# A change to a kernel

A Trainium2 kernel in Tile. Each change is traced through the code before it is run; then its result is given, and at the end why.

## The inputs

From the reference program:

~~~python
D_MODEL = 1024
BATCH = 1
SEQ = 256
DEPTH = 2
DN_HEADS = 8
DN_HEAD_DIM = 128
DN_WIDTH = DN_HEADS * DN_HEAD_DIM
DN_CONV = 4
DN_CHUNK = 64
SWA_Q_HEADS = 16
SWA_KV_HEADS = 2
SWA_HEAD_DIM = 64
SWA_GROUP = SWA_Q_HEADS // SWA_KV_HEADS
SWA_WIDTH = SWA_Q_HEADS * SWA_HEAD_DIM
SWA_KV_WIDTH = SWA_KV_HEADS * SWA_HEAD_DIM
WINDOW = 128
SWA_BLOCK = 128
ROPE_THETA = 500000.0
ROPE_DIM = SWA_HEAD_DIM // 4
D_FF = 2816
FFN_CONV = 3
EPS = 1e-6
IN_SIZES = (3 * DN_WIDTH, DN_WIDTH, DN_HEADS, DN_HEADS, SWA_WIDTH, SWA_KV_WIDTH, SWA_KV_WIDTH, D_MODEL, D_MODEL)
IN_TOTAL = 4 * DN_WIDTH + 2 * DN_HEADS + SWA_WIDTH + 2 * SWA_KV_WIDTH + 2 * D_MODEL
kernel_name = "hybrid_gdn_swa_sink_convffn_adaln"
~~~

The reference program's inputs, by name, type and shape:

~~~text
x: float32 [1, 256, 1024]
c: float32 [1, 1024]
positions: int32 [1, 256]
w_ada: float32 [2, 1024, 6144]
b_ada: float32 [2, 6144]
norm_mix: float32 [2, 1024]
w_in: float32 [2, 1024, 7440]
dn_conv: float32 [2, 4, 3072]
dn_a_log: float32 [2, 8]
dn_dt_bias: float32 [2, 8]
dn_norm: float32 [2, 128]
w_dn_out: float32 [2, 1024, 1024]
swa_q_norm: float32 [2, 64]
swa_k_norm: float32 [2, 64]
swa_sinks: float32 [2, 16]
w_swa_out: float32 [2, 1024, 1024]
w_o: float32 [2, 1024, 1024]
norm_ffn: float32 [2, 1024]
w_up: float32 [2, 1024, 5632]
ffn_conv: float32 [2, 3, 2816]
ffn_conv_b: float32 [2, 2816]
w_down: float32 [2, 2816, 1024]
~~~

## The kernel

This version passes the check below. Parts that the changes do not touch are left out, as marked.

~~~python
import numpy as np
import concourse.bass as bass
from concourse import mybir
F32 = mybir.dt.float32
F32R = mybir.dt.float32r
I32 = mybir.dt.int32
AF = mybir.ActivationFunctionType
ALU = mybir.AluOpType
AX = mybir.AxisListType
PSUM = bass.MemoryType.PSUM
P = 128
T = 256
D = 1024
KT = D // P
NL = 2
H = 8
FF = 2816
FT = FF // P
EPS = 1e-6
NEG = -1e30
NQ4 = 7
NCR = 2
BLOCK = 0.35
POST = (3.6, 3.2)
SOLVE8 = (18.0, 15.0)
SLOW = 1.5
UNITS = ((0, 1, 10, 11), (0, 10, 1, 11))
ZPOS = ((2, 4, 5, 8, 9, 10), (1, 2, 4, 6, 10, 11))
AHEAD = 1000
HPC = (4000, 4000)
ADC = ((2, 3, 2, 2), (3, 1, 3, 2))
GST = (1, 2)
FST = (4, 4)
FSN = ((1, 1), (1, 1))
HPN = 20000
HPE = (500, 2000)
LAST = 2
HPV = (5000, 30000)
GAPS = (16, 0)
SAQ = 448
NEAR = ((64, 128, 0, 192, 32, 96, 160, 224, 80), (64, 128, 48, 112, 16, 144, 176, 208, 240))
NEAR2 = (((64, 128), (128, 64), (64, 192), (192, 64), (64, 0), (0, 64)),
         ((128, 192), (128, 128), (96, 96), (64, 96), (96, 64), (0, 128)))
START = "A0 W0 W1 W2 A1 C0 C1 A2 W3 W4 W5 A3 C2 C3 A4 W6 W7 W8 A5 C4 R C5 A6 W9 W10 W11 A7 P C6 C7"
PC = {}
_o = 0
for _n, _w in (("b_ada", 48), ("nmix", 8), ("nffn", 8), ("conv", 96), ("fconv", 66), ("fbias", 22),
               ("dnn", 1), ("alog", 8), ("dtb", 8), ("qn", 64), ("kn", 64), ("sink", 16)):
    PC[_n] = (_o, _o + _w)
    _o += _w
NPAR = _o
CC = {}
_o = 0
for _n, _w in (("ident", 128), ("ones_d", 1), ("inv", 8), ("ones_h", 1), ("triu", 128), ("tril1", 128),
               ("triu1", 128), ("bid", 8), ("blk", 4), ("nblk", 4), ("neven", 1), ("one", 1)):
    CC[_n] = (_o, _o + _w)
    _o += _w
NCST = _o
DSPLIT = ((0, 8), (8, 16), (16, 22))
TWO_PI = 6.283185307179586
def _consts():
    c = np.zeros((P, NCST), np.float32)
    def put(n, v):
        c[:, CC[n][0]:CC[n][1]] = v
    i = np.arange(P)
    r, q = i[:, None], i[None, :]
    put("ident", r == q)
    put("ones_d", 1.0 / D)
    put("ones_h", 1.0 / P)
    put("triu", r <= q)
    put("tril1", r > q)
    put("triu1", r < q)
    k8 = ((r // 8) % 4 == np.arange(4)[None, :]).astype(np.float32)
    put("blk", k8)
    put("nblk", -k8)
    put("neven", np.where((r // 16) % 2 == 0, -1.0, 0.0))
    put("bid", (i[:, None] % 8) == np.arange(8)[None, :])
    put("inv", np.power(np.float32(500000.0), -np.arange(8, dtype=np.float32) / np.float32(8))[None, :])
    put("one", 1.0)
    return c
def trunk(tc, xT, cvec, pos, wada, wsa, wbig, wdn, par, cst, out):
    nc = tc.nc
    V, A, G, PE = nc.vector, nc.scalar, nc.gpsimd, nc.tensor
    from contextlib import ExitStack
    es = ExitStack()
    def pool(name, bufs, **kw):
        return es.enter_context(tc.tile_pool(name=name, bufs=bufs, **kw))
    cp = pool("const", 1)
    rawp = pool("wraw", 5)
    pool("gapw", 1).tile([P, GAPS[0]], F32, name="gap", tag="gapw")
    whp = pool("wh", 4)
    wlp = pool("wl", 4)
    pool("gapr", 1).tile([P, GAPS[1]], F32, name="gap", tag="gapr")
    big = pool("big", 1)
    wk = pool("wk", 2)
    sm = pool("sm", 1)
    accp = pool("acc", 3, space=PSUM)
    dnp = pool("dnps", 3, space=PSUM)
    atp = pool("atps", 2, space=PSUM)
    def acc(w=T, name="acc"):
        return accp.tile([P, w], F32, name=name, tag="acc")
    def ps(shape, name="ps"):
        return dnp.tile([P] + list(shape), F32, name=name, tag="dn")
    def pat(shape, name="pat"):
        return atp.tile([P] + list(shape), F32, name=name, tag="at")
    def bd(ap, pos_, n):
        shp = list(ap.shape)
        shp[pos_] = n
        return ap.broadcast_to(shp)
    def bc(ap, pos_, n):
        return bd(ap.unsqueeze(pos_), pos_, n)
    def after(ins, other):
        tc.add_manual_dep(ins.ins, other.ins.name, mybir.DependencyInfo(
            mybir.DependencyClass.NoSync, mybir.DependencyReason.DATA), reason="order")
        return ins
    ct = cp.tile([P, NCST], F32, name="ct")
    pt = cp.tile([P, NL, NPAR], F32, name="pt")
    cact = cp.tile([P, D], F32, name="cact")
    x = cp.tile([P, KT, T], F32, name="x")
    post = cp.tile([P, 2], I32, name="post")
    with tc.high_priority(offset=2 * HPN):
        for i in range(4):
            nc.sync.dma_start(x[:, 2 * i:2 * i + 2], xT[:, 2 * i:2 * i + 2])
        nc.scalar.dma_start(post, pos)
        e = CC["inv"][1]
        nc.scalar.dma_start(ct[:, 0:e], cst[:, 0:e])
        ep = PC["nffn"][1]
        nc.scalar.dma_start(pt[:, 0, 0:ep], par[:, 0, 0:ep])
        order = {"Q": nc.sync.dma_start(cact, cvec)}
    def queued(dma):
        order["Q"] = after(dma, order["Q"])
    def in_order(ins, engine="V"):
        return after(ins, order[engine])
    def load_rest():
        queued(nc.sync.dma_start(ct[:, e:], cst[:, e:]))
        queued(nc.sync.dma_start(pt[:, 0, ep:], par[:, 0, ep:]))
        queued(nc.sync.dma_start(pt[:, 1], par[:, 1]))
    def C(n, lo=0, hi=None):
        a, b = CC[n]
        return ct[:, a + lo:(b if hi is None else a + hi)]
    def PR(l, n, lo=0, hi=None):
        a, b = PC[n]
        return pt[:, l, a + lo:(b if hi is None else a + hi)]
    plan = []
    for l in range(NL):
        lead = 4 if l else 0
        plan += [(wbig[l, i], 1024) for i in range(lead)]
        plan += [(wsa[l, i], 864) for i in range(12)]
        plan += [(wbig[l, i], 1024) for i in range(lead, 116)]
        plan += [(wdn[l, f][:, a * P:b * P], (b - a) * P) for f in range(8) for a, b in DSPLIT]
    got = {}
    state = {"n": 0}
    LOOK = 3
    def load_chunk(i):
        src, n = plan[i]
        raw = rawp.tile([P, n], F32, name="raw", tag="raw")
        dma = nc.sync.dma_start(raw, src)
        if i < 12:
            queued(dma)
        got[i] = raw
    def past(i):
        l, c = divmod(i, 152)
        if 84 <= c < 128:
            s, n = divmod(c - 84, 5)
            b = (NEAR[l][s],) * 2 if n else (72, 72)
        elif c >= 128:
            s, n = divmod(c - 128, 4)
            b = NEAR2[l][s] if n else (72, 72)
        else:
            b = (64, 64)
        return b[0] // 4, b[1] // 4
    def split_chunk(i):
        raw, n = got[i], plan[i][1]
        oh, ol = past(i)
        h = whp.tile([P, 1088], F32R, name="wH", tag="wH")[:, oh:oh + 1024]
        lo = wlp.tile([P, 1088], F32R, name="wL", tag="wL")[:, ol:ol + 1024]
        if n == 864:
            h, lo = [t[:, 32:32 + 2 * SAQ].rearrange("p (k n) -> p k n", k=2)[:, :, 0:432] for t in (h, lo)]
            raw = raw.rearrange("p (k n) -> p k n", k=2)
        else:
            h, lo = h[:, 0:n], lo[:, 0:n]
        A.copy(h, raw)
        got[i] = (h, lo)
        V.tensor_tensor(lo, raw, h.bitcast(F32), ALU.subtract)
    nextc = {"i": 0}
    def weights():
        i = nextc["i"]
        nextc["i"] += 1
        while state["n"] < min(len(plan), i + 1 + LOOK):
            with tc.high_priority(offset=AHEAD):
                load_chunk(state["n"])
                split_chunk(state["n"])
            state["n"] += 1
        return got.pop(i)
    flow = {"t": 0.0, "live": [], "slow": 1.0}
    class Job:
        def __init__(self, gen):
            self.gen, self.at, self.done = gen, flow["t"], False
        def step(self):
            try:
                cost, wait = next(self.gen)
                flow["t"] += cost
                self.at = flow["t"] + wait * flow["slow"]
            except StopIteration:
                self.done = True
                flow["live"].remove(self)
    def spawn(gen, wait=0.0):
        job = Job(gen)
        job.at += wait
        flow["live"].append(job)
        return job
    def tick(us):
        flow["t"] += us
        due = [job for job in flow["live"] if job.at <= flow["t"]]
        while due:
            job = min(due, key=lambda job: job.at)
            due.remove(job)
            at = flow["t"]
            job.step()
            if flow["t"] > at:
                break
    def finish(job):
        while not job.done:
            finish_one()
    def finish_one():
        j = min(flow["live"], key=lambda j: j.at)
        flow["t"] = max(flow["t"], j.at)
        j.step()
    class Up:
        def __init__(self, engine, offset):
            self.engine, self.offset = engine, offset
        def __getattr__(self, name):
            def op(*args, **kw):
                with tc.high_priority(offset=self.offset):
                    return getattr(self.engine, name)(*args, **kw)
            return op
    def mm3(o, wh, wl, ah, al, first, last):
        PE.matmul(o, wh, ah, start=first, stop=False)
        PE.matmul(o, wh, al, start=False, stop=False)
        PE.matmul(o, wl, ah, start=False, stop=last)
    def proj(ah, al, w=T, alt=False):
        wh, wl = weights()
        wh = wh.rearrange("p (k n) -> p k n", n=P)
        wl = wl.rearrange("p (k n) -> p k n", n=P)
        p_ = ps([w], name="acc2") if alt else acc(w)
        for kt in range(KT):
            mm3(p_, wh[:, kt], wl[:, kt], ah(kt), al(kt), kt == 0, kt == KT - 1)
            tick(BLOCK)
        return p_
    mod = [cp.tile([P, 48], F32, name=f"mod{l}") for l in range(NL)]
    modp = [cp.tile([P, 48], F32, name=f"modp{l}") for l in range(NL)]
    order["A"] = A.activation(cact, cact, AF.Silu)
    def early():
        return big.tile([P, D], F32, name="early", tag="q4", bufs=NQ4)
    first = {}
    def ada_load(f):
        with tc.high_priority(offset=AHEAD):
            first[f] = early(), early()
            for g in (1, 0):
                queued(nc.sync.dma_start(first[f][g], wada[0, g * 8 + f]))
    def ada_first(f):
        with tc.high_priority(offset=HPN):
            for g in (1, 0):
                c, m = g * 8 + f, mod[0][:, g * 8 + f:g * 8 + f + 1]
                order["V"] = after(ada_dot(0, c, first[f][g]), order["V"])
                if g == 0 and "low" in order:
                    order["V"] = in_order(order.pop("low")())
                done.add((0, g, f))
                in_order(A.activation(m, modp[0][:, c:c + 1], AF.Identity, bias=PR(0, "b_ada", c, c + 1)), "A")
                if g == 1:
                    w = PR(0, "nmix", f, f + 1)
                    A.activation(a1[0][:, f:f + 1], m, AF.Identity, scale=w, bias=w)
    def ada_dot(l, f, raw):
        return V.scalar_tensor_tensor(raw, raw, 1.0, cact, op0=ALU.mult, op1=ALU.mult, accum_out=modp[l][:, f:f + 1])
    def ada_fetch(l, f):
        raw = rawp.tile([P, D], F32, name="raw", tag="raw")
        with tc.high_priority(offset=AHEAD):
            nc.sync.dma_start(raw, wada[l, f])
        return raw
    a1 = [cp.tile([P, 8], F32, name=f"a1_{l}") for l in range(NL)]
    a2 = [cp.tile([P, 8], F32, name=f"a2_{l}") for l in range(NL)]
    gt1h = [cp.tile([P, 8], F32, name=f"gt1h_{l}") for l in range(NL)]
    done = set()
    def need(l, g, lo, hi):
        assert all((l, g, i) in done for i in range(lo, hi)), (l, g, lo, hi)
    def ada_cols(l, g, lo, hi):
        done.update((l, g, i) for i in range(lo, hi))
        s = slice(g * 8 + lo, g * 8 + hi)
        V.tensor_tensor(mod[l][:, s], modp[l][:, s], PR(l, "b_ada", g * 8 + lo, g * 8 + hi), ALU.add)
        if g == 1:
            V.scalar_tensor_tensor(a1[l][:, lo:hi], mod[l][:, s], 1.0, PR(l, "nmix", lo, hi), op0=ALU.add, op1=ALU.mult)
        if g == 4:
            V.scalar_tensor_tensor(a2[l][:, lo:hi], mod[l][:, s], 1.0, PR(l, "nffn", lo, hi), op0=ALU.add, op1=ALU.mult)
        if g == 2:
            V.tensor_scalar(gt1h[l][:, lo:hi], mod[l][:, s], 0.5, None, op0=ALU.mult)
    adaq, adaf = [], []
    behind = {}
    def ada_push(l, groups):
        for g in groups:
            adaq.extend((l, g, f) for f in range(8))
    def ada_step(n=1):
        for _ in range(n):
            while adaq and len(adaf) < 2:
                l, g, f = adaq.pop(0)
                adaf.append((l, g, f, ada_fetch(l, g * 8 + f)))
            if adaf:
                l, g, f, raw = adaf.pop(0)
                dot = ada_dot(l, g * 8 + f, raw)
                if behind:
                    after(dot, behind["op"])
                if f % 4 == 3:
                    ada_cols(l, g, f - 3, f + 1)
    def seed(r, v, V):
        V.tensor_scalar(r.bitcast(I32), v.bitcast(I32), -0.5, 1597463007.0, op0=ALU.mult, op1=ALU.add)
    newton = {}
    def rsq_small(v, shape, name, V=V):
        r = sm.tile([P] + shape, F32, name=name)
        t = sm.tile([P] + shape, F32, name=name + "_t")
        seed(r, v, V)
        for _ in range(3):
            V.tensor_tensor(t, r, r, ALU.mult)
            V.scalar_tensor_tensor(t, t, -0.5, v, op0=ALU.mult, op1=ALU.mult)
            last = V.scalar_tensor_tensor(r, t, 1.5, r, op0=ALU.add, op1=ALU.mult)
        newton["last"] = last
        return r
    def t1(name):
        return wk.tile([P, T], F32, name=name, tag="t1", bufs=4)
    def d1(name):
        return wk.tile([P, T], F32, name=name, tag="d1", bufs=4)
    def d2(name, shape=(4, P)):
        return wk.tile([P] + list(shape), F32, name=name, tag="d2", bufs=3)
    def at2(name, shape=(4, P)):
        return wk.tile([P] + list(shape), F32, name=name, tag="at2", bufs=5)
    ssq = {}
    def ssq_add(kt):
        if kt == 0:
            s = wk.tile([P, T], F32, name="ssq", tag="k2", bufs=1)
            A.activation(s, x[:, 0], AF.Square)
            ssq["t"] = s
        else:
            q = t1("sqx")
            A.activation(q, x[:, kt], AF.Square)
            V.tensor_tensor(ssq["t"], ssq["t"], q, ALU.add)
    class Raw:
        def __init__(self, a, sh):
            self.a, self.sh = a, sh
            self.h = big.tile([P, KT, T + 32], F32R, name="xH", tag="s10")
            self.l = big.tile([P, KT, T + 32], F32R, name="xL", tag="s6")
        def tile(self, kt):
            h, c = self.h[:, kt, 0:T], self.a[:, kt:kt + 1]
            A.activation(h, x[:, kt], AF.Identity, scale=c)
            V.scalar_tensor_tensor(self.l[:, kt, 0:T], x[:, kt], c, h.bitcast(F32), op0=ALU.mult, op1=ALU.subtract)
            h, c = self.h[:, kt, T:T + 2], bd(self.sh[:, kt:kt + 1], 1, 2)
            A.copy(h, c)
            V.tensor_tensor(self.l[:, kt, T:T + 2], c, h.bitcast(F32), ALU.subtract)
        def proj(self, r, scale=1.0, alt=False):
            p_ = proj(lambda kt: self.h[:, kt, 0:T + 2], lambda kt: self.l[:, kt, 0:T + 2], T + 2, alt)
            with tc.high_priority(offset=HPN):
                t = t1("pr")
                V.tensor_tensor(t, p_[:, 0:T], r, ALU.mult)
                c = sm.tile([P, 1], F32, name="pc", bufs=3)
                A.activation(c, p_[:, T:T + 1], AF.Identity, scale=scale)
            return t, c
    class Norm:
        def __init__(self, a, sh):
            self.a, self.sh = a, sh
            pv = ps([2], name="ps_ms")
            for tb in range(2):
                self.first = PE.matmul(pv[:, tb:tb + 1], ssq["t"][:, tb * P:tb * P + P], C("ones_d"),
                                       start=True, stop=True)
            vx = sm.tile([P, 2], F32, name="vx")
            V.tensor_scalar(vx, pv, EPS, None, op0=ALU.add)
            rx = rsq_small(vx, [2], "rx")
            self.last = newton["last"]
            pr = ps([T], name="ps_rx")
            for tb in range(2):
                PE.transpose(pr[:, tb * P:tb * P + P], bd(rx[:, tb:tb + 1], 1, P), C("ident"))
            self.r = wk.tile([P, T], F32, name="rbc", tag="rbc", bufs=1)
            A.copy(self.r, pr)
            self.h = big.tile([P, KT, T], F32R, name="hH", tag="hH")
            self.l = big.tile([P, KT, T], F32R, name="hL", tag="hL")
        def tile(self, kt, whole=False):
            t = t1("ht")
            ht = V.scalar_tensor_tensor(t, x[:, kt], self.a[:, kt:kt + 1], self.r, op0=ALU.mult, op1=ALU.mult)
            h = None
            if whole:
                h = wk.tile([P, T], F32, name="h32", tag="cr", bufs=NCR)
                in_order(A.activation(h, t, AF.Identity, bias=self.sh[:, kt:kt + 1]), "A")
            hh_ = A.activation(self.h[:, kt], t, AF.Identity, bias=self.sh[:, kt:kt + 1])
            def low():
                return V.scalar_tensor_tensor(self.l[:, kt], t, self.sh[:, kt:kt + 1], self.h[:, kt].bitcast(F32),
                                              op0=ALU.add, op1=ALU.subtract)
            if whole:
                order["A"], order["V"], order["low"] = in_order(hh_, "A"), ht, low
            else:
                low()
            return h
    cs = cp.tile([P, 2, 2, 8], F32, name="cs")
    def rope_tables():
        pf = t1("pf")[:, 0:2]
        in_order(V.tensor_copy(pf, post))
        ang = t1("ang")[:, 0:16].rearrange("p (a b) -> p a b", b=8)
        V.tensor_tensor(ang, bc(pf, 2, 8), bc(C("inv"), 1, 2), ALU.mult)
        parts = []
        rem = TWO_PI
        for _ in range(3):
            m, e = np.frexp(rem)
            p = float(np.ldexp(np.floor(m * 256.0) / 256.0, e))
            parts.append(p)
            rem -= p
        parts.append(float(np.float32(rem)))
        MAGIC = 12582912.0
        for idx, (off, add) in enumerate(((0.25, 0.5 * np.pi), (0.0, 0.0))):
            kf = t1("kf")[:, 0:16].rearrange("p (a b) -> p a b", b=8)
            V.tensor_scalar(kf, ang, float(1.0 / TWO_PI), float(off), op0=ALU.mult, op1=ALU.add)
            V.tensor_scalar(kf, kf, MAGIC, None, op0=ALU.add)
            V.tensor_scalar(kf, kf, -MAGIC, None, op0=ALU.add)
            rr = t1("rr")[:, 0:16].rearrange("p (a b) -> p a b", b=8)
            V.scalar_tensor_tensor(rr, kf, -parts[0], ang, op0=ALU.mult, op1=ALU.add)
            for p in parts[1:]:
                V.scalar_tensor_tensor(rr, kf, -p, rr, op0=ALU.mult, op1=ALU.add)
            if add:
                V.tensor_scalar(rr, rr, float(add), None, op0=ALU.add)
            V.tensor_scalar(rr, rr, 3.1415925, -3.1415925, op0=ALU.min, op1=ALU.max)
            first["sin"] = in_order(A.activation(cs[:, idx], rr, AF.Sin), "A")
    def quad(name):
        return big.tile([P, 4, T], F32, name=name, tag="q4", bufs=NQ4)
    with tc.high_priority(offset=HPN):
        for kt in range(KT):
            ssq_add(kt)
    for l in range(NL):
        if l == 0:
            ada_push(l, (2, 4, 3, 5))
        with tc.high_priority(offset=HPN):
            nrm = Norm(a1[l], mod[l][:, 0:8])
        ga = [None, None]
        if l:
            ga[0] = quad("ga0")
            for f in range(4):
                with tc.high_priority(offset=HPN):
                    nrm.tile(f)
                t, c = rawx.proj(nrm.r, 0.5)
                A.activation(ga[0][:, f], t, AF.Tanh, bias=c, scale=0.5)
        hh, hl = nrm.h, nrm.l
        tok = big.tile([P, 2, 1152], F32, name="tok", tag="s10")
        vtok = sm.tile([P, 2, P], F32, name="vtok")
        ab = sm.tile([P, 2, 16], F32, name="ab")
        pa = [[acc(432, name=f"pa{g}_0"), ps([432], name=f"pa{g}_1")] for g in range(3)]
        if l == 0:
            order["V"] = nrm.last
            for step in START.split():
                what = step[0]
                n = int(step[1:] or 0)
                if what == "R":
                    rope_tables()
                elif what == "P":
                    with tc.high_priority(offset=AHEAD):
                        load_rest()
                elif what == "A":
                    ada_load(n)
                elif what == "W":
                    with tc.high_priority(offset=AHEAD):
                        load_chunk(n)
                else:
                    ada_first(n)
                    with tc.high_priority(offset=HPN):
                        h32 = nrm.tile(n, True)
                    for g in range(3):
                        w = got[n // 2 * 3 + g].rearrange("p (k n) -> p k n", k=2)[:, n % 2]
                        for tb in range(2):
                            PE.matmul(pa[g][tb], h32[:, tb * P:tb * P + P], w, start=n == 0, stop=n == KT - 1)
            with tc.high_priority(offset=HPN):
                order["V"] = in_order(order.pop("low")())
            state["n"] = nextc["i"] = 12
        else:
            for i in range(12):
                if i % 3 == 0:
                    for kt in (i // 3 * 2, i // 3 * 2 + 1):
                        if kt >= 4:
                            nrm.tile(kt)
                wh, wl = weights()
                for k4 in range(2):
                    kt = i // 3 * 2 + k4
                    for tb in range(2):
                        sl = slice(tb * P, tb * P + P)
                        o = pa[i % 3][tb]
                        PE.matmul(o, hh[:, kt, sl], wh[:, k4], start=kt == 0, stop=False)
                        PE.matmul(o, hh[:, kt, sl], wl[:, k4], start=False, stop=False)
                        PE.matmul(o, hl[:, kt, sl], wh[:, k4], start=False, stop=kt == KT - 1)
        for tb in range(2):
            A.copy(ab[:, tb], pa[0][tb][:, 0:16])
            A.copy(tok[:, tb, 0:416], pa[0][tb][:, 16:432])
            A.copy(tok[:, tb, 416:848], pa[1][tb])
            A.copy(tok[:, tb, 848:1152], pa[2][tb][:, 0:304])
            A.copy(vtok[:, tb], pa[2][tb][:, 304:432])
        with tc.high_priority(offset=HPN):
            dec = sm.tile([P, 9, 2, 8], F32, name="dec")
            va = dec[:, 0]
            V.tensor_tensor(va, ab[:, :, 0:8], bc(PR(l, "dtb"), 1, 2), ALU.add)
            ev = dec[:, 1]
            V.scalar_tensor_tensor(ev, va, -1.0, va, op0=ALU.mult, op1=ALU.min)
            after(A.activation(ev, ev, AF.Exp), first["sin"])
            dn_ = dec[:, 2]
            V.tensor_scalar(dn_, ev, 2.0, None, op0=ALU.add)
            V.reciprocal(dn_, dn_)
            sv = dec[:, 3]
            V.tensor_tensor(sv, ev, dn_, ALU.mult)
            s2 = dec[:, 4]
            V.tensor_tensor(s2, sv, sv, ALU.mult)
            pl = dec[:, 5]
            V.tensor_scalar(pl, s2, 1.0 / 17, None, op0=ALU.mult)
            for k in (15, 13, 11, 9, 7, 5, 3):
                V.scalar_tensor_tensor(pl, pl, 1.0 / k, s2, op0=ALU.add, op1=ALU.mult)
            V.scalar_tensor_tensor(pl, pl, 1.0, sv, op0=ALU.add, op1=ALU.mult)
            V.tensor_scalar(va, va, 0.0, None, op0=ALU.max)
            V.scalar_tensor_tensor(va, pl, 2.0, va, op0=ALU.mult, op1=ALU.add)
            ea = sm.tile([P, 8], F32, name="ea")
            after(A.activation(ea, PR(l, "alog"), AF.Exp), order["A"])
            gt = dec[:, 6]
            V.scalar_tensor_tensor(gt, va, -1.0, bc(ea, 1, 2), op0=ALU.mult, op1=ALU.mult)
            beta = dec[:, 7]
            A.activation(beta, ab[:, :, 8:16], AF.Exp, scale=-1.0)
            V.tensor_scalar(beta, beta, 1.0, None, op0=ALU.add)
            V.reciprocal(beta, beta)
            pg = ps([2, 8], name="ps_gc")
            for ch in range(2):
                PE.matmul(pg[:, ch], C("triu"), gt[:, ch], start=True, stop=True)
            gcc = dec[:, 8]
            V.tensor_copy(gcc, pg)
            negc = sm.tile([P, 8], F32, name="negc")
            A.activation(negc, gcc[:, 1], AF.Exp)
            V.tensor_scalar(negc, negc, -1.0, None, op0=ALU.mult)
            ngc = sm.tile([P, 2, 8], F32, name="ngc")
            V.tensor_scalar(ngc, pg, -1.0, None, op0=ALU.mult)
        exps, last_silu = [], []
        dmat = big.tile([P, 16, P], F32, name="dmat", tag="s6")
        egb = big.tile([P, 8, P], F32, name="egb", tag="egb")
        for q4 in range(4):
# ... lines 539 to 550 left out
        def at(t):
            return lambda kt: t[:, kt]
        kq = [None] * H
        cw = PR(l, "conv").rearrange("p (n t) -> p n t", t=4)
        def conv_tile(hd, which):
# ... lines 556 to 560 left out
            else:
                dst = wk.tile([P, T], F32, name="vv", tag="vv", bufs=2)
            w_ = cw[:, which * 8 + hd]
            with tc.high_priority(offset=HPV[l]):
                cr = wk.tile([P, T], F32, name="cr", tag="cr", bufs=NCR)
# ... lines 566 to 572 left out
        class Half:
            def __init__(self, hf):
                self.hf = hf
                self.hs = slice(hf * 4, hf * 4 + 4)
                self.v = {}
            def conv(self, j, which):
                v_ = conv_tile(self.hf * 4 + j, which)
                if which == 2:
                    self.v[j] = v_
            def post(self, j):
                hd = self.hf * 4 + j
                v_ = self.v.pop(j)
                if j == 0:
                    self.vt = quad("vt").rearrange("p a (b c) -> p a b c", c=P)
                    self.n2 = sm.tile([P, 2, 4], F32, name="n2", bufs=2)
                k2 = wk.tile([P, T], F32, name="k2", tag="k2", bufs=1)
# ... lines 589 to 599 left out
            def system(self):
# ... lines 601 to 604 left out
                sj = sm.tile([P, 2, 4], F32, name="sj")
                VB.reciprocal(sj, n2)
                VB.tensor_tensor(sj, sj, beta[:, :, hs], ALU.mult)
                kws = sm.tile([P, 4], F32, name="kws")
                VB.tensor_tensor(kws, sj[:, 0], dmat[:, hf * 8:hf * 8 + 4, 127], ALU.mult)
                yield 0.0, 4.0
                lq = self.lq = big.tile([P, 8, 2, P], F32, name="lq", tag=f"lq{hf}")
# ... lines 612 to 626 left out
                kw = self.kw = big.tile([P, 4, P], F32, name="kw", tag="kw")
# ... lines 628 to 633 left out
            def inverse(self):
# ... lines 635 to 650 left out
                for r_ in range(7):
                    nb = sm.tile([P, 8, 8], F32, name="nb", bufs=7)
# ... lines 653 to 712 left out
                for j in range(8):
                    PE.transpose(p1[lo, j], um[lo, j, lo], C("ident")[lo, lo])
                ut = d2("ut128", (8, 64))
                AB.copy(ut[lo], p1[lo])
                yield 0.5, 1.1
                p2 = ps([8, 64], name="ps_y128")
                for j in range(8):
                    PE.matmul(p2[hi, j], lq[lo, j, 0, hi], ut[lo, j], start=True, stop=True)
                yt = d2("yt128", (8, 64))
                AB.copy(yt[hi], p2[hi])
                yield 0.5, 1.1
# ... lines 724 to 728 left out
            def solve(self):
                hf, lq, um, vt = self.hf, self.lq, self.um, self.vt
                py = ps([4, P], name="ps_y0")
                for j in range(4):
                    PE.matmul(py[:, j], um[:, j], vt[:, j, 0], start=True, stop=True)
                y0 = d2("y0")
                AB.copy(y0, py)
                yield 0.45, 1.1
                pS = ps([4, P], name="ps_S")
                for j in range(4):
                    PE.matmul(pS[:, j], self.kw[:, j], y0[:, j], start=True, stop=True)
                s1 = d2("s1")
                AB.copy(s1, pS)
                yield 0.45, 1.1
# ... lines 743 to 751 left out
                for j in range(4):
                    PE.matmul(py[:, j], um[:, 4 + j], vt[:, j, 1], start=True, stop=True)
                y1 = d2("y1")
                AB.copy(y1, py)
                seen["solved"] = True
# ... lines 757 to 761 left out
                def norm(j):
                    for ch in range(2):
                        PE.matmul(pm[:, ch, j:j + 1], sos[j][:, ch * P:ch * P + P], C("ones_h"), start=True, stop=True)
# ... lines 765 to 787 left out
                vo_ = sm.tile([P, 2, 4], F32, name="vo_")
# ... lines 789 to 791 left out
                for j in range(4):
# ... lines 793 to 797 left out
                    o_ = big.tile([P, 2, T], F32R, name="oHL", tag="kq", bufs=H)
# ... lines 799 to 802 left out
        def attention_prep(tb):
            qk = tok[:, tb].rearrange("p (h d) -> p h d", d=64)
            ss = sm.tile([P, 18], F32, name="ss", bufs=2)
# ... lines 806 to 840 left out
        def attention(tb, kv):
            ts = slice(tb * P, tb * P + P)
            def scores(name, blk):
                out = []
                for b in range(2):
                    o = pat([4, P], name=name)
                    for p_ in range(2):
                        PE.matmul(o[:, 2 * p_:2 * p_ + 2], qT[:, kv * 4 + 2 * b + p_, ts], kbd[:, kv, blk],
                                  start=True, stop=True)
                    out.append(o)
                return out
# ... lines 852 to 866 left out
            for i in range(2):
# ... lines 868 to 870 left out
                mx = sm.tile([P, 4], F32, name="mx", bufs=4)
                VB.tensor_reduce(mx, s, axis=AX.X, op=ALU.max)
                nm = sm.tile([P, 4], F32, name="nm", bufs=4)
                VB.scalar_tensor_tensor(nm, mx, -1.0, rq[:, tb, hs], op0=ALU.mult, op1=ALU.mult)
                VB.tensor_tensor(nm, nm, nsink[:, hs], ALU.min)
                es_ = sm.tile([P, 4], F32, name="es", bufs=4)
                VB.tensor_tensor(es_, nm, PR(l, "sink")[:, hs], ALU.add)
                after(AB.activation(es_, es_, AF.Exp), last_silu[-1])
                sme = sm.tile([P, 4], F32, name="sme", bufs=4)
# ... lines 880 to 913 left out
        for hd in range(H):
            kq[hd] = big.tile([P, 2, T], F32, name="kq", tag="kq", bufs=H)
        ha, hb = Half(0), Half(1)
        flow["slow"] = SLOW
        VB, AB, GB = (Up(e, HPC[l]) for e in (V, A, G))
# ... lines 919 to 924 left out
        qT = big.tile([P, 8, T], F32, name="qT", tag="s5")
        kbd = big.tile([P, 2, 2, 2, P], F32, name="kbd", tag="kbd")
        G.memset(kbd, 0.0)
        rq = sm.tile([P, 2, 16], F32, name="rq")
        knq = sm.tile([P, 64], F32, name="knq")
        in_order(V.tensor_copy(knq[:, 0:16], PR(l, "kn", 0, 16)))
        in_order(V.tensor_tensor(knq[:, 16:64], PR(l, "kn", 16, 64), PR(l, "qn", 16, 64), ALU.mult))
        nsink = sm.tile([P, 16], F32, name="nsink")
        in_order(V.tensor_scalar(nsink, PR(l, "sink"), -1.0, None, op0=ALU.mult))
        zq = [None, None]
        def z_tile(f):
            if f % 4 == 0:
                zq[f // 4] = quad("zs")
            z = zq[f // 4][:, f % 4]
            nz_["n"] = f
            pz = proj(at(hh), at(hl))
            with tc.high_priority(offset=HPN):
                last_silu.append(after(A.activation(z, pz, AF.Silu), exps[3]))
# ... lines 943 to 945 left out
        def half(h):
            while not all((h.hf, j) in seen and seen[h.hf, j].done for j in range(4)):
                yield 0.0, 0.5
            while h.hf and "solved" not in seen:
                yield 0.0, 0.5
            yield from h.system()
            yield from h.inverse()
            yield from h.solve()
        def units():
            for c in UNITS[l]:
                yield from attention(c // 10, c % 10)
# ... lines 957 to 971 left out
        def gate(q, f):
            if f % 4 == 0:
                q[f // 4] = quad("gate")
            p_ = proj(at(hh), at(hl))
            with tc.high_priority(offset=HPN):
                A.activation(q[f // 4][:, f % 4], p_, AF.Tanh, scale=0.5)
            ada_step(GST[l])
# ... lines 979 to 981 left out
        sH = big.tile([P, 8, T], F32R, name="sH", tag="s10")
        sL = big.tile([P, 8, T], F32R, name="sL", tag="s6")
# ... lines 984 to 997 left out
        mH = big.tile([P, 8, T], F32R, name="mH", tag="hH")
        mL = big.tile([P, 8, T], F32R, name="mL", tag="hL")
# ... lines 1000 to 1009 left out
        for f in range(8):
            pp_ = proj(at(mH), at(mL), alt=f % 2)
            with tc.high_priority(offset=HPN):
                V.scalar_tensor_tensor(x[:, f], pp_, gt1h[l][:, f:f + 1], x[:, f], op0=ALU.mult, op1=ALU.add)
                ssq_add(f)
                rawx.tile(f)
# ... lines 1016 to 1018 left out
        with tc.high_priority(offset=HPN):
# ... lines 1020 to 1022 left out
        for i in range(FT):
            if i < 8:
                gp.append(big.tile([P, 2, T], F32R, name="g_a", tag="kq", bufs=H))
            else:
                if i % 2 == 0:
                    q = big.tile([P, 2, 2, T], F32R, name="g_b", tag="q4", bufs=NQ4)
# ... lines 1029 to 1032 left out
        def tiles():
            with tc.high_priority(offset=HPN):
                for kt in range(KT):
                    nrm.tile(kt)
# ... lines 1037 to 1067 left out
        for f in range(8):
# ... lines 1069 to 1079 left out
            if l + 1 < NL:
                with tc.high_priority(offset=HPN):
# ... lines 1082 to 1084 left out
                    rawx.tile(f)
# ... lines 1086 to 1090 left out
    def add(w, cols):
        for a in cols:
            tiles.append(w[:, a:a + P].reshape(KT, P, P).transpose(1, 0, 2).reshape(P, KT * P))
# ... lines 1094 to 1131 left out
    def put(n, v):
        par[:, :, PC[n][0]:PC[n][1]] = v
# ... lines 1134 to 1145 left out
_ORDER = ["xT", "cvec", "pos", "wada", "wsa", "wbig", "wdn", "par", "cst"]
def kernel(**inputs):
# ... lines 1148 to 1152 left out
    args = [nc.dram_tensor(n, f[n].shape, mybir.dt.from_np(f[n].dtype), kind="ExternalInput").ap() for n in _ORDER]
    out = nc.dram_tensor("out", (P, KT, T), F32, kind="ExternalOutput").ap()
# ... lines 1155 to 1160 left out
~~~

## The check

Each version is built for the chip and then run in the instruction-level simulator with its race detector on. The run must end, and the outputs must be finite and agree with the reference within bounds. A version can fail by a data race, a semaphore race, a deadlock, NaN or inf, wrong values, a read of memory that it has not written, or a refusal by the build. The simulator fills memory that was never written with NaN and refuses most reads of bytes that still belong to an earlier tile. Tile gives a tile its slot at its first write; tiles of one tag take their slots in the order in which the code first writes them, while other ready work may be reordered; a deadlock over slots is found when the kernel is built.

## Change 1, to the kernel above

~~~diff
--- before.py
+++ after.py
@@ -36,7 +36,7 @@
 HPE = (500, 2000)
 LAST = 2
 HPV = (5000, 30000)
-GAPS = (16, 0)
+GAP = 16
 SAQ = 448
 NEAR = ((64, 128, 0, 192, 32, 96, 160, 224, 80), (64, 128, 48, 112, 16, 144, 176, 208, 240))
 NEAR2 = (((64, 128), (128, 64), (64, 192), (192, 64), (64, 0), (0, 64)),
@@ -86,11 +86,10 @@
     def pool(name, bufs, **kw):
         return es.enter_context(tc.tile_pool(name=name, bufs=bufs, **kw))
     cp = pool("const", 1)
-    rawp = pool("wraw", 5)
-    pool("gapw", 1).tile([P, GAPS[0]], F32, name="gap", tag="gapw")
+    rawp = pool("wraw", 6)
+    pool("gapw", 1).tile([P, GAP], F32, name="gap", tag="gapw")
     whp = pool("wh", 4)
     wlp = pool("wl", 4)
-    pool("gapr", 1).tile([P, GAPS[1]], F32, name="gap", tag="gapr")
     big = pool("big", 1)
     wk = pool("wk", 2)
     sm = pool("sm", 1)
@@ -328,7 +327,7 @@
     def d1(name):
         return wk.tile([P, T], F32, name=name, tag="d1", bufs=4)
     def d2(name, shape=(4, P)):
-        return wk.tile([P] + list(shape), F32, name=name, tag="d2", bufs=3)
+        return wk.tile([P] + list(shape), F32, name=name, tag="d2", bufs=2)
     def at2(name, shape=(4, P)):
         return wk.tile([P] + list(shape), F32, name=name, tag="at2", bufs=5)
     ssq = {}
~~~

### Trace

1. The hunks, in order.
- `GAPS = (16, 0)` becomes `GAP = 16`.
- `rawp` goes from 5 to 6 slots. Tag "raw" is at most [128, 1024] fp32, 4096 B per partition.
- The `gapw` tile now reads `GAP`, and the zero-width `gapr` pool is gone.
- Tag "d2" in pool wk goes from 3 slots to 2. A slot is [4, 128] or [8, 64] fp32, 2048 B.

2. Names. `GAPS[0]` and `GAPS[1]` had one printed use each, and both are replaced or removed. `GAP` is defined at module level before `trunk`. The gapr tile was 0 columns wide and never written, so no access or wait goes with it. Closed.

3. Space. The change adds 4096 − 2048 = 2048 B per partition. The printed tiles before the change give:
- const: 2160 + 3272 + 4096 + 8192 + about 1100 = about 18.8 KB
- raw 20480; wh and wl 34816
- big: q4 28672, s10 and s6 18432, hH and hL 16384, egb 4096, lq0 and lq1 16384, kw 2048, kq 16384, s5 8192, kbd 4096, total 114688
- wk: t1 4096, d1 4096, d2 6144, at2 10240, k2 1024, rbc 1024, cr 2048, vv 2048, total 30720
- sm: about 5.2 KB

That is about 224.8 KB, and about 226.9 KB after. The Trainium skill gives 224 KiB (229376 B) active and about 208 KiB after the descriptor scratch. The passing sum already exceeds 212992, so that reserve cannot be what binds this build. Against 229376 about 2.5 KB remain, less tiles in left-out lines. The total cannot be completed, so a refusal for space stays possible but unproven.

4. Six raw slots. `weights()` keeps at most i + 1 + `LOOK` chunks started, and each raw is read by `A.copy(h, raw)` and the V subtract. At START, chunks W0..W11 go through the same tag, and their readers are the fp32 matmuls on `got[...]`. W0, W1, W2, W3, W4 fill five slots and W5 the sixth. W6 reuses W0's slot after C0 and C1 read it, and C1 precedes W6 in the string. W9 follows C5 and takes W3's slot, read in C2 and C3. A further slot only loosens these waits. Closed.

5. Two d2 slots. Who writes d2? In `inverse`, `ut128` then `yt128`; in `solve`, `y0`, `s1`, `y1`. Other uses in `inverse` may sit in left-out lines. `ut128` is read by `ps_y128`, whose copy is `yt128`; two slots suffice there. `y0` then reuses the slot of `ut128`, whose reader is earlier work, and `s1` that of `yt128`, whose reader comes before `solve`. No cycle so far.

6. Does `y1` get a slot? The order is `y0` slot A, `s1` slot B, `y1` slot A again. So `AB.copy(y1, py)` must wait for every reader of `y0`. The printed reader is `PE.matmul(pS[:, j], self.kw[:, j], y0[:, j], ...)`, which precedes `s1`. If that is the last, the change is safe.

7. Is there a later reader? `y0` and `y1` are the per-chunk solutions and `s1` the state after chunk 0. `lq` carries a second plane per block (`lq[lo, j, 0, hi]` uses only plane 0), and `sos[j]` covers two chunks, `sos[j][:, ch * P:ch * P + P]`, after `y1`. A head's output for chunk 0 has to come from `y0`, and for chunk 1 from `s1` and `y1`. The lines between `s1` and `y1` (743 to 751) are left out, but must make the chunk-1 right-hand side from `s1` and allot the next `py`. The output most likely stands in 765 to 787, after `y1`.

8. Can that later reader run before `y1` is written? It does not read `y1`, so ready work could be hoisted. Its PSUM tile is the limit: tag "dn" has 3 slots. `py` of `y1` holds one until `AB.copy(y1, py)`, which waits for `y0`. With per-head outputs, at most two heads' tiles fit beside it, and each is released only after its chunk-1 half, which needs `y1`. The reads of `y0` by heads 2 and 3 then lack a bank. So `y1` waits on `y0`'s release, that on a PSUM slot, that on `y1`: a cycle. The old count of 3 is exactly `y0`, `s1`, `y1` live together. The output's PSUM pool is in left-out lines, so this is likely rather than certain.

9. Data safety. Slot reuse carries release waits, so here, where no run-time loop keeps a value for its next iteration, fewer slots cannot give stale values or a race; the failure form is a slot deadlock at build.

10. Forecast: the new raw slot is harmless and space is tight but open. The riskiest place is `y1 = d2("y1")` with two slots while `y0` is still to be read for chunk 0's output. A slot deadlock found at build is the expected first failure.

Verdict before the run: it deadlocks (chance of passing: 27 in 100).

### Result

The version deadlocked.

~~~text
DeadlockException: Deadlock detected!
Tile kbd_8073 (needed by I-8074, InstMemset from kernel.py::926) is waiting for a slot of tag 'kbd' (without tag= or offset=, a tile's tag is its name) of pool 'big' (bufs=1); all of that tag's slots are held by kbd_1003.
Tile nsink_8079 (needed by I-8080, InstTensorScalarPtr from kernel.py::932) is waiting for a slot of tag 'nsink' (without tag= or offset=, a tile's tag is its name) of pool 'sm' (bufs=1); all of that tag's slots are held by nsink_1009.
Tile sL_2170 (needed by I-2497, InstTensorTensor from kernel.py::234) is waiting for a slot of tag 's6' of pool 'big' (bufs=1); all of that tag's slots are held by dmat_436.
Tile y1_2522 (needed by I-2523, InstTensorCopy from kernel.py::234) is waiting for a slot of tag 'd2' of pool 'wk' (bufs=2); all of that tag's slots are held by s1_2450, y0_2424.
Tile xH_4255 (needed by I-4293, InstTensorCopy from kernel.py::353) is waiting for a slot of tag 's10' of pool 'big' (bufs=1); all of that tag's slots are held by sH_2169.
Tile ps_cur_2922 (needed by I-2923, InstMatmult from kernel.py::847) is waiting for a slot of tag 'at' of pool 'atps' (bufs=2); all of that tag's slots are held by ps_o_2491, ps_o_2902.
Tile gate_3073 (needed by I-3202, InstActivation from kernel.py::976) is waiting for a slot of tag 'q4' of pool 'big' (bufs=7); all of that tag's slots are held by gate_2171, gate_2465, gate_2815, um_2826, vt_1347, zs_1123, zs_1616.
Tile acc_3418 (needed by I-3419, InstMatmult from kernel.py::237) is waiting for a slot of tag 'acc' (without tag= or offset=, a tile's tag is its name) of pool 'acc' (bufs=3); all of that tag's slots are held by acc_3080, acc_3212, acc_3304.
Tile wH_3584 (needed by I-3586, InstTensorCopy from kernel.py::181) is waiting for a slot of tag 'wH' (without tag= or offset=, a tile's tag is its name) of pool 'wh' (bufs=4); all of that tag's slots are held by wH_3076, wH_3208, wH_3300, wH_3414.
[cut]
~~~

## Trying a fix

Steps 6 to 8 named it: y1_2522 waits on 'd2' (bufs=2), held by s1_2450 and y0_2424. y1 needs a third place without the 2048 B that the change saved; plane 0 of `lq`, likely dead after `inverse`, supplies it.

~~~diff
--- before.py
+++ after.py
@@ -751,5 +751,5 @@
                 for j in range(4):
                     PE.matmul(py[:, j], um[:, 4 + j], vt[:, j, 1], start=True, stop=True)
-                y1 = d2("y1")
+                y1 = lq[:, 4:8, 0]
                 AB.copy(y1, py)
                 seen["solved"] = True
~~~

`y1` no longer allots a slot, so `y0` and `s1` can stay live in the two d2 slots. Half 0's inverse got past with two, and `lq` is likely held for the output through its plane 1 anyway. The view is [P, 4, 128] and space stays that of change 1. The main risk is a left-out output line that still reads plane 0 and would get wrong values; a smaller one is space, whose total is still unproven. Chance of passing: 77 in 100.

The patched version passed the check.

The run confirms that `y1` needs no d2 slot, that blocks 4 to 7 of plane 0 of `lq` can hold it with right values, and that `raw` at six and `d2` at two both build; the patched version was not run on a chip. That plane 0 is dead after `inverse` was a guess at left-out lines. The pass supports only what the patch needs: nothing that comes after `AB.copy(y1, py)` needs the old contents of those blocks. The patch cures the fault and keeps the whole change; it ties `y1` to the life of `lq`. No other printed place needs mending.

## Why change 1 failed

The rule is in the check's statement of Tile, by which a tile takes its slot at its first write, and in Tile's release of a tile, which depends on all of its accessors. A tag therefore needs a slot for each tile that must be live at once: a new tile can take an earlier tile's slot only if the earlier tile's remaining accesses can run before the new tile is written. Before the change the third slot let `y0`, `s1` and `y1` live together. Which later access holds the first two is not named; likely it is the head output in left-out lines.

On a chip. The build stops while the instructions are being ordered, so no program exists and nothing reaches a chip.

The trace in hindsight. The forecast of the trace was right, and steps 6 to 8 decided it. Step 8's cycle through "dn" banks rested on left-out lines; the printed part of the message lists no wait on 'dn', so it stays unproven.

Step 3's listed items sum to about 224.7 thousand bytes; the 64 B of the `gapw` tile, which its list omits, bring that to its "about 224.8 KB" within rounding, so its totals and "about 2.5 KB remain" stand. Its doubt about space is settled by the patched version, which keeps six raw slots and two d2 slots and passed. Step 4's harmless sixth raw slot is borne out by the same run.

To carry over. When a change lowers `bufs` of a shared tag, count the tiles of that tag that must be live at once in each user, here `y0`, `s1` and `y1` in `solve`, including a tile with a remaining reader that cannot run before the last one is written.
